# A change to a kernel

A Trainium2 kernel in raw Bass for eight cores. Each change is traced through the code before it is run; then its result is given, and at the end why.

## The inputs

From the reference program:

~~~python
D_MODEL = 1024
BATCH = 8
SEQ = 4096
DEPTH = 2
MLSTM_HEADS = 4
MLSTM_HEAD_DIM = D_MODEL // 8
MLSTM_WIDTH = MLSTM_HEADS * MLSTM_HEAD_DIM
MLSTM_CHUNK = 64
MLA_HEADS = 4
MLA_NOPE_DIM = D_MODEL // 8
MLA_ROPE_DIM = 64
MLA_V_DIM = D_MODEL // 8
MLA_Q_LORA = D_MODEL // 4
MLA_KV_LORA = D_MODEL // 8
MLA_WIDTH = MLA_HEADS * MLA_V_DIM
ROPE_THETA = 10000.0
ATTN_BLOCK = 128
POOL_WINDOWS = (2, 4, 8, 16)
POOL_GROUPS = len(POOL_WINDOWS)
POOL_GROUP_DIM = D_MODEL // POOL_GROUPS
FFN_DIM = ((8 * D_MODEL // 3 + 127) // 128) * 128
CONV_WIDTH = 3
LN_EPS = 1e-5
RMS_EPS = 1e-6
DEEPNORM_ALPHA = (2 * DEPTH) ** 0.25
DEEPNORM_BETA = (8 * DEPTH) ** -0.25
N_EVEN = (DEPTH + 1) // 2
N_ODD = DEPTH // 2
IN_SIZES = (MLSTM_WIDTH, MLSTM_WIDTH, MLSTM_WIDTH, MLSTM_WIDTH, MLSTM_HEADS, MLSTM_HEADS,
            MLA_Q_LORA, MLA_KV_LORA, MLA_ROPE_DIM)
IN_COLS = sum(IN_SIZES)
def setup_inputs(seed: int = 0) -> dict:
    key = jax.random.key(seed)
    ks = jax.random.split(key, 24)
    f32 = jnp.float32
    def nrm(k, shape, scale):
        return jax.random.normal(k, shape, f32) * scale
    x = jax.random.normal(ks[0], (BATCH, SEQ, D_MODEL), f32)
    positions = (jnp.arange(SEQ, dtype=jnp.int32)[None, :]
                 + jax.random.randint(ks[1], (BATCH, 1), 0, 1024, dtype=jnp.int32))
    v_lo = 2 * MLSTM_WIDTH
    even_w_in = nrm(ks[2], (N_EVEN, D_MODEL, IN_COLS), D_MODEL ** -0.5)
    even_w_in = even_w_in.at[..., v_lo:v_lo + MLSTM_WIDTH].multiply(DEEPNORM_BETA)
    even_b_igate = -2.0 + nrm(ks[3], (N_EVEN, MLSTM_HEADS), 0.1)
    even_b_fgate = jnp.linspace(3.0, 6.0, MLSTM_HEADS, dtype=f32)[None] + nrm(ks[4], (N_EVEN, MLSTM_HEADS), 0.1)
    even_mlstm_norm = 1.0 + nrm(ks[5], (N_EVEN, MLSTM_WIDTH), 0.05)
    even_q_norm = 1.0 + nrm(ks[6], (N_EVEN, MLA_Q_LORA), 0.05)
    even_kv_norm = 1.0 + nrm(ks[7], (N_EVEN, MLA_KV_LORA), 0.05)
    even_w_uq = nrm(ks[8], (N_EVEN, MLA_Q_LORA, MLA_HEADS * (MLA_NOPE_DIM + MLA_ROPE_DIM)), MLA_Q_LORA ** -0.5)
    w_ukv = nrm(ks[9], (N_EVEN, MLA_KV_LORA, MLA_HEADS, MLA_NOPE_DIM + MLA_V_DIM), MLA_KV_LORA ** -0.5)
    even_w_ukv = w_ukv.at[..., MLA_NOPE_DIM:].multiply(DEEPNORM_BETA).reshape(N_EVEN, MLA_KV_LORA, -1)
    even_w_out = nrm(ks[10], (N_EVEN, MLSTM_WIDTH + MLA_WIDTH, D_MODEL), DEEPNORM_BETA * (MLSTM_WIDTH + MLA_WIDTH) ** -0.5)
    odd_pool_w = nrm(ks[11], (N_ODD, POOL_GROUPS, POOL_GROUP_DIM, POOL_GROUP_DIM), DEEPNORM_BETA * POOL_GROUP_DIM ** -0.5)
    odd_layer_scale = 1.0 + nrm(ks[12], (N_ODD, D_MODEL), 0.1)
    ffn_w_up = nrm(ks[13], (DEPTH, D_MODEL, 2 * FFN_DIM), DEEPNORM_BETA * D_MODEL ** -0.5)
    ffn_conv_w = nrm(ks[14], (DEPTH, CONV_WIDTH, 2 * FFN_DIM), CONV_WIDTH ** -0.5)
    ffn_conv_b = nrm(ks[15], (DEPTH, 2 * FFN_DIM), 0.02)
    ffn_w_down = nrm(ks[16], (DEPTH, FFN_DIM, D_MODEL), DEEPNORM_BETA * FFN_DIM ** -0.5)
    ln_mix_g = 1.0 + nrm(ks[17], (DEPTH, D_MODEL), 0.05)
    ln_mix_b = nrm(ks[18], (DEPTH, D_MODEL), 0.02)
    ln_ffn_g = 1.0 + nrm(ks[19], (DEPTH, D_MODEL), 0.05)
    ln_ffn_b = nrm(ks[20], (DEPTH, D_MODEL), 0.02)
    return {"x": x, "positions": positions,
            "even_w_in": even_w_in, "even_b_igate": even_b_igate, "even_b_fgate": even_b_fgate,
            "even_mlstm_norm": even_mlstm_norm, "even_q_norm": even_q_norm, "even_kv_norm": even_kv_norm,
            "even_w_uq": even_w_uq, "even_w_ukv": even_w_ukv, "even_w_out": even_w_out,
            "odd_pool_w": odd_pool_w, "odd_layer_scale": odd_layer_scale,
            "ffn_w_up": ffn_w_up, "ffn_conv_w": ffn_conv_w, "ffn_conv_b": ffn_conv_b, "ffn_w_down": ffn_w_down,
            "ln_mix_g": ln_mix_g, "ln_mix_b": ln_mix_b, "ln_ffn_g": ln_ffn_g, "ln_ffn_b": ln_ffn_b}
~~~

## The kernel

This version passes the check below. Parts that the changes do not touch are left out, as marked.

~~~python
import numpy as np
import concourse.bass as bass
import concourse.mybir as mybir
from concourse.bass_utils import run_bass_kernel_spmd
F32 = mybir.dt.float32
BF16 = mybir.dt.bfloat16
I32 = mybir.dt.int32
ALU = mybir.AluOpType
AF = mybir.ActivationFunctionType
AX = mybir.AxisListType
D = 1024
S = 4096
FF = 2816
NT = S // 128
ALPHA = float((2 * 2) ** 0.25)
LN_EPS = 1e-5
RMS_EPS = 1e-6
ARENA_LO, ARENA_HI = 16512, 229344
SIZE = {F32: 4, BF16: 2, I32: 4}
PI = float(np.pi)
NWIN = 2696
ATT_SCALE = float(192 ** -0.5)
LNK = float(np.log(128 ** -0.5))
WIN = (2, 4, 8, 16)
CH = 1024
class Arena:
    def __init__(self, nc):
        self.nc = nc
        self.off = ARENA_LO
        self.n = 0
    def alloc(self, name, shape, dtype):
        nb = SIZE[dtype]
        for k in shape[1:]:
            nb *= k
        off = (self.off + 31) // 32 * 32
        assert off + nb <= ARENA_HI, ("SBUF overflow", name, off, nb)
        self.off = off + nb
        self.n += 1
        return self.nc.alloc_sbuf_tensor_at("%s_%d" % (name, self.n), list(shape), dtype, offset=off)
class Own:
    def __init__(self, sem):
        self.sem = sem
        self.n = 0
    def one(self):
        self.n += 1
        return 1
class Named:
    def __init__(self, **by):
        self.by = by
    def __getattr__(self, name):
        return self.by[name]
def semaphores(nc, text):
    by = {}
    for word in text.split():
        name, _, count = word.partition("*")
        by[name] = [nc.alloc_semaphore("%s%d" % (name, i)) for i in range(int(count))] if count else nc.alloc_semaphore(name)
    return Named(**by)
def interleave(gens):
    gens = [g for g in gens if g is not None]
    while gens:
        for g in list(gens):
            try:
                next(g)
            except StopIteration:
                gens.remove(g)
def meet(e, s, k):
    e.drain().then_inc(s.phase_met, 1)
    e.wait_ge(s.phase_met, 5 * k)
def mixer_memory(nc, A, ps):
# ... lines 70 to 74 left out
    m.by.update(
# ... lines 76 to 85 left out
        APT=a("APT", [128, 512], BF16), Xs=a("Xs", [128, 4, 129], F32), sq=a("sq", [128, 4, 128], F32),
# ... lines 87 to 89 left out
        PT=[a("PT", [128, 512], BF16) for _ in range(3)], y=[a("y", [128, D], BF16) for _ in range(2)],
# ... lines 91 to 102 left out
WIN_GROUPS = ((2048, 2440), (0, 512), (512, 1024), (1024, 2048))
# ... lines 104 to 166 left out
def setup_vector(v, s, own, m):
# ... lines 168 to 175 left out
    v.wait_ge(own.sem, own.n)
    v.scalar_tensor_tensor(m.ang[:], m.kf[:], -6.28125, m.ang[:], op0=ALU.mult, op1=ALU.add).then_inc(own.sem, own.one())
    v.wait_ge(own.sem, own.n)
    v.scalar_tensor_tensor(m.ang[:], m.kf[:], -float(2 * np.pi - 6.28125), m.ang[:], op0=ALU.mult,
                           op1=ALU.add).then_inc(own.sem, own.one())
    v.wait_ge(own.sem, own.n)
    v.tensor_scalar(m.r2[:], m.ang[:], PI / 2, None, op0=ALU.add).then_inc(own.sem, own.one())
    for r in (m.r2, m.ang):
        v.wait_ge(own.sem, own.n)
        v.tensor_scalar(m.kf[:], r[:], PI, None, op0=ALU.is_gt).then_inc(own.sem, own.one())
        v.wait_ge(own.sem, own.n)
        v.scalar_tensor_tensor(r[:], m.kf[:], -2 * PI, r[:], op0=ALU.mult, op1=ALU.add).then_inc(own.sem, own.one())
        v.wait_ge(own.sem, own.n)
        v.tensor_scalar(m.kf[:], r[:], -PI, None, op0=ALU.is_lt).then_inc(own.sem, own.one())
        v.wait_ge(own.sem, own.n)
        v.scalar_tensor_tensor(r[:], m.kf[:], 2 * PI, r[:], op0=ALU.mult, op1=ALU.add).then_inc(s.angle_ready, 1)
        v.wait_ge(s.angle_ready, 1 if r is m.r2 else 2)
    v.wait_ge(s.rope_weights_staged, 16 * 5)
# ... lines 194 to 214 left out
def setup_scalar(a, s, m):
    a.wait_ge(s.angle_ready, 1)
    a.activation(m.r2[:], m.r2[:], AF.Sin).then_inc(s.rope_made, 1)
    a.wait_ge(s.angle_ready, 2)
    a.activation(m.ang[:], m.ang[:], AF.Sin).then_inc(s.rope_made, 1)
    a.wait_ge(s.consts_made, 1)
BEATS = 20
USES = 22
(U_CQ, U_MS, U_QM, U_YT, U_KM, U_NUM, U_NUM1, U_GC, U_W0, U_KV, U_KV1, U_CQT, U_V, U_W1, U_KT, U_UQN, U_OG, U_UQR, U_KR,
 U_KN, U_XT, U_VU) = range(USES)
def bf(t):
    return t[:, :].bitcast(BF16)
def att_groups(i):
    return [(h, list(range(g, min(g + 4, i + 1)))) for h in range(4) for g in range(0, i + 1, 4)]
def att_base(i):
    return sum(4 * ((k + 4) // 4) for k in range(i))
def att_at(r, beat):
    if not 0 <= r - 1 < NT:
        return []
    n = len(att_groups(r - 1))
    return [k for k in range(n) if k * BEATS // n == beat]
def use_bank(m, r, k):
    return m.ps[5 + (r * USES + k) % 3]
def use_exists(r, k):
    if k in (U_MS, U_NUM, U_NUM1, U_KV, U_KV1):
        return 0 <= r - 1 < NT
    if k in (U_YT, U_W0, U_W1):
        return 0 <= r - 2 < NT
    if k == U_XT:
        return r + 1 < NT
    return 0 <= r < NT
# ... lines 246 to 294 left out
    def to_features(bank, w, cols, xT):
        for h in range(cols // 128):
            for k in range(8):
                t = e.matmul(bank[:, h * 128:(h + 1) * 128], w[:, k, h * 128:(h + 1) * 128], xT[:, k, :], start=k == 0, stop=k == 7)
        return t
    def to_tokens(bank, w, cols, xT):
        for k in range(8):
            t = e.matmul(bank[:, 0:cols], xT[:, k, :], w[:, k, 0:cols], start=k == 0, stop=k == 7)
        return t
    def x_transposes(t):
        b = t % 2
        e.wait_ge(s.xb_loaded[b], 16 * (t // 2 + 1))
        wait_bank(e, s, t - 1, U_XT)
        o = bf(use_bank(m, t - 1, U_XT))
        for k in range(8):
            i = e.transpose(o[:, k * 128:(k + 1) * 128], m.xb[b][:, k * 128:(k + 1) * 128], ident[:])
        i.then_inc(s.x_transposed, 1)
# ... lines 312 to 324 left out
    def values(i, n):
        h, kbs = att_groups(i)[n]
        g = att_base(i) + n
        acc = m.ps[h // 2][:, (h % 2) * 129:(h % 2) * 129 + 129]
        if kbs[0] == 0 and h % 2 == 0 and i:
            e.wait_ge(s.att_ready, 2 * (i - 1) + h // 2 + 1)
        e.wait_ge(s.p_ready, g + 1)
        for gi, kb in enumerate(kbs):
            t = e.matmul(acc, m.PT[g % 3][:, gi * 128:(gi + 1) * 128], m.vaug[:, kb, h, 0:129], start=kb == 0, stop=kb == i)
        t.then_inc(s.pv_summed, 1)
# ... lines 335 to 487 left out
def mixer_vector(v, s, own, m):
    def xT_copy(t):
        v.wait_ge(s.x_transposed, t + 1)
        v.tensor_copy(m.xT[t % 2][:], bf(use_bank(m, t - 1, U_XT)).rearrange("p (c t) -> p c t", c=8)).then_inc(s.xT_ready, 1)
    def project(r, beat):
        t, g, cs = r, m.gA[r % 2], m.cs[r % 2]
        if beat == 0:
            v.wait_ge(s.cq_summed, t + 1)
            if t >= 2:
                v.wait_ge(s.den_ready, t - 1)
                v.wait_ge(s.vscale_ready, t - 1)
                v.wait_ge(s.vscaled_ready, t - 1)
            v.tensor_tensor(g[:, 0:8], use_bank(m, r, U_CQ)[:, 0:8], m.bg[:], op=ALU.add).then_inc(s.gates_ready, 1)
        elif beat == 4:
            v.wait_ge(s.cq_squared, t + 1)
            v.tensor_reduce(m.gC[:, 0:1], m.csq[:, 0:256], AX.X, ALU.add).then_inc(own.sem, own.one())
            v.tensor_reduce(m.gC[:, 1:2], m.csq[:, 256:384], AX.X, ALU.add).then_inc(s.cq_sums_ready, 1)
        elif beat == 6:
            v.wait_ge(s.gates_summed, t + 1)
            v.tensor_copy(g[:, 12:20], use_bank(m, r, U_GC)[:, 0:8]).then_inc(s.gates_copied, 1)
            v.wait_ge(s.gates_copied, t + 1)
            v.tensor_tensor(g[:, 20:24], g[:, 0:4], g[:, 12:16], op=ALU.add).then_inc(s.gates_cum_ready, 1)
        elif beat == 8:
            v.wait_ge(s.cq_rms_ready, t + 1)
# ... lines 512 to 536 left out
        elif beat == 16:
# ... lines 538 to 541 left out
            v.wait_ge(s.kr_turned, t + 1)
            v.tensor_tensor(m.krT[:, t * 128:(t + 1) * 128], m.rk[:, 0, :], m.rk[:, 1, :], op=ALU.add).then_inc(s.kr_ready, 1)
        elif beat == 18:
            if t + 1 < NT:
# ... lines 546 to 550 left out
    def remember(r, beat):
# ... lines 552 to 570 left out
        elif beat == 9:
            for h in range(4):
# ... lines 573 to 577 left out
                v.scalar_tensor_tensor(m.U32[:, h, :], m.U32[:, h, :], m.ebt[(u - 1) % 3][:, h:h + 1], o, op0=ALU.mult,
                                       op1=ALU.add).then_inc(s.state_summed, 1)
        elif beat == 10:
            v.wait_ge(s.hm_squared, u + 1)
            v.tensor_reduce(gB[:, 8:12], m.sq[:], AX.X, ALU.add).then_inc(s.hm_sums_ready, 1)
        elif beat == 14:
            v.wait_ge(s.hm_rms_ready, u + 1)
# ... lines 585 to 604 left out
    def map_out(r, beat):
        w = r - 2
        xr, st = m.xr[w % 2], m.st
        if beat in (8, 11):
# ... lines 609 to 612 left out
            v.scalar_tensor_tensor(xr[:, n * 512:(n + 1) * 512], xr[:, n * 512:(n + 1) * 512], ALPHA,
                                   use_bank(m, r, U_W1 if n else U_W0)[:, :], op0=ALU.mult, op1=ALU.add).then_inc(s.mixed_ready, 1)
        elif beat == 12:
            if w:
# ... lines 617 to 623 left out
    def shift(w):
        v.wait_ge(s.mixed_scaled, w + 1)
        xr = m.xr[w % 2]
        v.tensor_tensor(xr[:], xr[:], m.gb[:, 1, :], op=ALU.add).then_inc(s.mixed_normed, 1)
    xT_copy(0)
    for r in range(NT + 2):
# ... lines 630 to 645 left out
def mixer_scalar(a, s, own, m):
    def exp_scores(i, n):
        h, kbs = att_groups(i)[n]
        g, nn = att_base(i) + n, len(kbs) * 128
        a.wait_ge(s.scores_summed, g + 1)
        if g >= 3:
            a.wait_ge(s.pv_summed, g - 2)
        a.activation(m.PT[g % 3][:, 0:nn], m.ps[2 + g % 3][:, 0:nn], AF.Exp, scale=ATT_SCALE).then_inc(s.p_ready, 1)
    def project(r, beat):
        t, g = r, m.gA[r % 2]
        if beat == 0:
# ... lines 657 to 662 left out
            a.wait_ge(own.sem, own.n)
            a.activation(g[:, 8:12], g[:, 8:12], AF.Ln, bias=m.cst[:, 0:1]).then_inc(s.softplus_ready, 1)
        elif beat == 2:
            a.wait_ge(s.qm_summed, t + 1)
# ... lines 667 to 674 left out
        elif beat == 7:
            a.wait_ge(s.gates_cum_ready, t + 1)
            a.activation(g[:, 24:28], g[:, 20:24], AF.Exp, bias=m.cst[:, 1:2]).then_inc(own.sem, own.one())
            a.activation(g[:, 28:32], g[:, 12:16], AF.Exp, scale=-1.0).then_inc(own.sem, own.one())
            if t >= 2:
# ... lines 680 to 685 left out
        elif beat == 14:
            a.wait_ge(s.og_summed, t + 1)
            a.activation(m.og[:], use_bank(m, r, U_OG)[:, :], AF.Exp, scale=-1.0).then_inc(s.og_exp_ready, 1)
            a.wait_ge(s.og_exp_ready, t + 1)
            a.activation(m.og[:], m.og[:], AF.Ln, bias=m.cst[:, 0:1]).then_inc(own.sem, own.one())
        elif beat == 15:
            a.wait_ge(own.sem, own.n)
# ... lines 693 to 699 left out
    def remember(r, beat):
        u = r - 1
        if beat == 5:
            for j in range(2):
                a.wait_ge(s.mnum_summed, 2 * u + j + 1)
                if u and j == 0:
                    a.wait_ge(s.hm_ready, u)
                a.activation(m.Xs[:, 2 * j:2 * j + 2, :].rearrange("p h d -> p (h d)"), use_bank(m, r, U_NUM + j)[:, 0:258],
                             AF.Copy).then_inc(s.mnum_ready, 1)
    def map_out(r, beat):
        w = r - 2
        if beat == 3:
            a.wait_ge(s.y_transposed, w + 1)
            a.activation(m.yT[:].rearrange("p c t -> p (c t)"), bf(use_bank(m, r, U_YT)), AF.Copy).then_inc(s.yT_ready, 1)
        elif beat == 18:
            a.wait_ge(s.mixed_rstd_ready, w + 1)
            xr = m.xr[w % 2]
            a.activation(xr[:], xr[:], AF.Identity, bias=m.st[:, 15:16], scale=m.st[:, 14:15]).then_inc(s.mixed_centred, 1)
    for r in range(NT + 2):
        u = r - 1
# ... lines 720 to 732 left out
def load_xb(p, s, m, x, t):
    if t >= 2:
        p.wait_ge(s.x_transposed, t - 1)
    p.dma_start(out=m.xb[t % 2][:], in_=x[t * 128:(t + 1) * 128, :]).then_inc(s.xb_loaded[t % 2], 16)
def mixer_pool(p, s, own, m, x, bf_weights):
    def project(r, beat):
# ... lines 739 to 748 left out
        elif beat == 5:
# ... lines 750 to 753 left out
            p.wait_ge(own.sem, own.n)
            p.tensor_scalar(gC[:, 2:4], gC[:, 2:4], RMS_EPS, None, op0=ALU.add).then_inc(own.sem, own.one())
            p.wait_ge(own.sem, own.n)
            p.tensor_tensor(gC[:, 2:4], gC[:, 2:4], m.cst[:, 2:4], op=ALU.pow).then_inc(s.cq_rms_ready, 1)
# ... lines 758 to 769 left out
        elif beat == 17:
            p.wait_ge(s.qr_turned, t + 1)
            p.wait_ge(s.og_gain_ready, t + 1)
            q = m.qT[t % 2][:, 4:8, :].rearrange("p (b k) t -> p b k t", k=2)
            p.tensor_tensor(q[0:64, :, 0, :], m.rq[0:64, 0, :, :], m.rq[0:64, 1, :, :], op=ALU.add).then_inc(own.sem, own.one())
            p.wait_ge(own.sem, own.n)
            p.tensor_tensor(q[64:128, :, 1, :], m.rq[64:128, 0, :, :], m.rq[64:128, 1, :, :], op=ALU.add).then_inc(s.qr_ready, 1)
            p.wait_ge(s.qr_ready, t + 1)
    def remember(r, beat):
# ... lines 779 to 784 left out
        elif beat == 11:
# ... lines 786 to 790 left out
            p.wait_ge(own.sem, own.n)
            p.tensor_scalar(gB[:, 16:20], gB[:, 16:20], 1.0 / 128, RMS_EPS, op0=ALU.mult, op1=ALU.add).then_inc(
                own.sem, own.one())
            p.wait_ge(own.sem, own.n)
# ... lines 795 to 805 left out
    def rstd(w):
        st = m.st
        p.wait_ge(s.mixed_var_ready, w + 1)
        p.tensor_scalar(st[:, 14:15], st[:, 13:14], LN_EPS, None, op0=ALU.add).then_inc(own.sem, own.one())
        p.wait_ge(own.sem, own.n)
        p.tensor_tensor(st[:, 14:15], st[:, 14:15], m.cst[:, 2:3], op=ALU.pow).then_inc(own.sem, own.one())
        p.wait_ge(own.sem, own.n)
        p.tensor_tensor(st[:, 15:16], st[:, 12:13], st[:, 14:15], op=ALU.mult).then_inc(own.sem, own.one())
        p.wait_ge(own.sem, own.n)
        p.tensor_scalar(st[:, 15:16], st[:, 15:16], -1.0, None, op0=ALU.mult).then_inc(s.mixed_rstd_ready, 1)
    def scale(w):
        p.wait_ge(s.mixed_centred, w + 1)
        xr = m.xr[w % 2]
        p.tensor_tensor(xr[:], xr[:], m.gb[:, 0, :], op=ALU.mult).then_inc(s.mixed_scaled, 1)
# ... lines 820 to 833 left out
    def load_cs(t):
        if t >= 2:
            q.wait_ge(s.kr_turned, t - 1)
            q.wait_ge(s.qr_turned, t - 1)
        for k in range(4):
            q.dma_start(out=m.cs[t % 2][k * 32:(k + 1) * 32], in_=tab[:, t // 8 * 32:t // 8 * 32 + 32, t % 8 * 128:t % 8 * 128 + 128].
                        rearrange("a p t -> p a t")).then_inc(s.cs_loaded[t % 2], 16)
    def load_xr(w):
        if w >= 2:
            q.wait_ge(s.mixed_stored[w % 2], 16 * (w // 2))
        q.dma_start(out=m.xr[w % 2][:], in_=x[w * 128:(w + 1) * 128, :]).then_inc(s.xr_loaded[w % 2], 16)
    def store(w):
        q.wait_ge(s.mixed_normed, w + 1)
        q.dma_start(out=x1[w * 128:(w + 1) * 128, :], in_=m.xr[w % 2][:]).then_inc(s.mixed_stored[w % 2], 16)
# ... lines 848 to 860 left out
TT = 512
NTT = S // TT
TILES = 2 * NTT
SLOTS = 44
NWD = 4
NY = 4
NXR = 7
HROWS = 25
DOWN_PLACE = {j: 26 + j for j in range(22)}
# ... lines 870 to 872 left out
LAST_NORM, LAST_SCALE, LAST_SHIFT, LAST_STORE, LAST_RELOAD = 27, 28, 30, 31, 33
TURN_AT = {15: 0, 19: 1, 25: 2, 32: 3}
BANKS = (0, 1, 2, 7)
PLACES = SLOTS * (TILES + 1)
def downs_at(g):
    tt, sl = divmod(g, SLOTS)
    return [(t, d) for t in (tt - 1, tt) if 0 <= t < TILES for d in range(44) if SLOTS * t + DOWN_PLACE[d] == g]
def step_at(g, first, tiles):
    gap = 7 if tiles is POOLED else 3
    w, r = divmod(g - SLOTS - first, SLOTS)
    return [(w, r // gap)] if r % gap == 0 and r < 4 * gap and w in tiles else []
def loaded(B):
    return 32 * (B // NXR) + 16
def stored(B):
    return 32 * (B // NXR) + 32
POOLED, LAST = range(NTT), range(NTT, TILES)
def bank_uses():
    uses = [("turn", 0, k) for k in range(4)]
    for g in range(PLACES):
        tt, sl = divmod(g, SLOTS)
        if tt < TILES:
            uses.append(("up", tt, sl))
        if tt + 1 < TILES and sl in TURN_AT:
            uses.append(("turn", tt + 1, TURN_AT[sl]))
        for kind, first in (("mapA", MAP), ("mapB", MAP + 2), ("poolA", POOL), ("poolB", POOL + 2)):
            uses += [(kind, w, k) for w, k in step_at(g, first, POOLED)]
    return uses
USE_LIST = bank_uses()
USE_AT = {u: n for n, u in enumerate(USE_LIST)}
def shared_bank(f, *use):
    return f.ps[BANKS[USE_AT[use] % 4]]
def wait_shared_bank(e, s, *use):
# ... lines 905 to 907 left out
    kind, tt, k = USE_LIST[n]
    if kind == "up":
        e.wait_ge(s.conv_summed, tt * 44 + k + 1)
    elif kind == "turn":
        e.wait_ge(s.fxT_ready, 4 * tt + k + 1)
# ... lines 913 to 927 left out
        hT=a("hT", [128, HROWS, TT], BF16), xT=[a("xT", [128, 8, TT], BF16) for _ in range(2)],
        wd=[a("wd", [128, 2, 512], BF16) for _ in range(NWD)], xb=[a("xb", [128, D], BF16) for _ in range(2)],
        y=[a("y", [128, TT], F32) for _ in range(NY)], nb=[a("nb", [128, D], BF16) for _ in range(2)],
        pT=a("pT", [128, 8, 128], BF16), hal=a("hal", [128, 44, 2], F32), H=a("H", [128, 44, 2], F32),
        ht=a("ht", [128, 2, 11], F32), st=a("st", [128, NXR, 16], F32), st2=a("st2", [128, NXR, 16], F32),
        mhalf=a("mhalf", [128, 1], F32), gcol=a("gcol", [128, 8], F32))
    xr0 = A.off
    f.by["xr"] = [a("xr", [128, D], F32) for _ in range(NXR)]
    end = A.off
    A.off = xr0
    f.by.update(stg=a("stg", [128, 8, 256], F32), lsb=a("lsb", [128, D], F32), idf=a("idf", [128, 128], F32),
                tmp=a("tmp", [128, 128], F32), rcn=a("rcn", [128, 128], F32), rci=a("rci", [128, 128], I32),
                brs=a("brs", [128, 512], F32), brm=a("brm", [128, 512], BF16))
    assert A.off <= end
    A.off = end
    return f
def trunk_tensor(e, s, f, c):
    def transposes(tt, k):
        m = 4 * tt + k
        e.wait_ge(s.xbs_loaded[m % 2], 16 * (m // 2 + 1))
        wait_shared_bank(e, s, "turn", tt, k)
        o = bf(shared_bank(f, "turn", tt, k))
        for q in range(8):
            t = e.transpose(o[:, q * 128:(q + 1) * 128], f.xb[m % 2][:, q * 128:(q + 1) * 128], c.ident[:])
        t.then_inc(s.fx_transposed, 1)
    def up(tt, sl):
        j, half = divmod(sl, 2)
        if tt % NTT == 0 and sl % 4 == 0:
            e.wait_ge(s.wup_loaded[j // 2], 64 * (tt // NTT + 1))
        if sl == 0:
            e.wait_ge(s.fxT_ready, 4 * (tt + 1))
        wait_shared_bank(e, s, "up", tt, sl)
        jj = j + 22 * half
        for q in range(8):
            t = e.matmul(shared_bank(f, "up", tt, sl)[:, :], f.wup[:, q, jj * 128:(jj + 1) * 128], f.xT[tt % 2][:, q, :],
                         start=q == 0, stop=q == 7)
        t.then_inc(s.up_summed, 1)
    def down(tt, d):
        n, j = divmod(d, 22)
        g = tt * 22 + d // 2
        if n == 0:
            e.wait_ge(s.h_ready, 22 * tt + j + 1)
        if d % 2 == 0:
            e.wait_ge(s.wd_loaded[g % NWD], 16 * (g // NWD + 1))
        for k in range(4):
            if j == 0 and (tt or n):
                e.wait_ge(s.down_added, 8 * tt + 4 * n + k - 3)
            t = e.matmul(f.ps[3 + k][:, :], f.hT[:, (tt * 22 + j) % HROWS, k * 128:(k + 1) * 128], f.wd[g % NWD][:, d % 2, :],
                         start=j == 0, stop=j == 21)
            if j == 21 and k < 3:
                t.then_inc(s.down_summed, 1)
        t.then_inc(s.down_done, 1)
    def pool(w, k, half):
        B = 4 * w + k
        use = ("poolB" if half else "poolA", w, k)
        wait_shared_bank(e, s, *use)
        e.wait_ge(s.n_ready, B + 1)
        W = f.Wc if B else f.Wc0
        for j in range(4 * half, 4 * half + 4):
            o = shared_bank(f, *use)[:, (j % 4) * 128:(j % 4 + 1) * 128]
            t = e.matmul(o, f.nb[B % 2][:, j * 128:(j + 1) * 128], W[:, j // 2, :], start=True, stop=B == 0)
            if B:
                t = e.matmul(o, f.nb[(B - 1) % 2][:, j * 128:(j + 1) * 128], f.Wp[:, j // 2, :], start=False, stop=True)
        t.then_inc(s.pool_summed, 1)
    def pool_map(w, k, half):
        B = 4 * w + k
        use = ("mapB" if half else "mapA", w, k)
        wait_shared_bank(e, s, *use)
        e.wait_ge(s.pT_ready, 2 * B + 2)
        o = shared_bank(f, *use)
        e.matmul(o[:, :], f.ones[:], f.brow[:, half * 512:(half + 1) * 512], start=True, stop=False)
        for g in (2 * half, 2 * half + 1):
            for q in range(2):
                t = e.matmul(o[:, (g % 2) * 256:(g % 2 + 1) * 256], f.pT[:, 2 * g + q, :], f.pw[:, 2 * g + q, :], start=False,
                             stop=2 * (g % 2) + q == 3)
        t.then_inc(s.pool_mapped, 1)
    for k in range(4):
        transposes(0, k)
    for g in range(PLACES):
        tt, sl = divmod(g, SLOTS)
        if tt < TILES:
            up(tt, sl)
        for t, d in downs_at(g):
            down(t, d)
        if tt + 1 < TILES and sl in TURN_AT:
            transposes(tt + 1, TURN_AT[sl])
        if tt == 1 and sl == 28:
            e.wait_ge(s.windows_ready, 4)
            e.wait_ge(s.pool_weights_ready, 2)
        for half in range(2):
            for w, k in step_at(g, MAP + 2 * half, POOLED):
                pool_map(w, k, half)
        for half in range(2):
            for w, k in step_at(g, POOL + 2 * half, POOLED):
                pool(w, k, half)
def trunk_scalar(a, s, f):
    def xT_copy(tt, k):
        a.wait_ge(s.fx_transposed, 4 * tt + k + 1)
        a.activation(f.xT[tt % 2][:, :, k * 128:(k + 1) * 128], bf(shared_bank(f, "turn", tt, k)).rearrange("p (c t) -> p c t", c=8),
                     AF.Copy).then_inc(s.fxT_ready, 1)
    def tap2(i):
        tt, sl = divmod(i, 44)
        j, half = divmod(sl, 2)
        jj = j + 22 * half
        p, y, cw = shared_bank(f, "up", tt, sl), f.y[i % NY], f.cw[tt // NTT]
        if sl in (0, 22):
            a.wait_ge(s.halo_taken, 2 * tt + 1 + sl // 22)
        a.wait_ge(s.up_summed, i + 1)
        if i >= NY:
            a.wait_ge(s.h_ready, (i - NY) // 2 + 1)
        a.activation(f.hal[:, jj, :], p[:, TT - 2:TT], AF.Copy)
        a.activation(y[:], p[:, :], AF.Identity, bias=cw[:, jj, 3:4], scale=cw[:, jj, 2:3]).then_inc(s.tap2_ready, 1)
        a.wait_ge(s.tap2_ready, i + 1)
        a.activation(y[:, 0:1], y[:, 0:1], AF.Identity, bias=f.H[:, jj, 0:1])
        a.activation(y[:, 1:2], y[:, 1:2], AF.Identity, bias=f.H[:, jj, 1:2]).then_inc(s.edges_ready, 1)
    def silu(i):
        y = f.y[i % NY]
        a.wait_ge(s.conv_summed, i + 1)
        a.activation(y[:], y[:], AF.Silu).then_inc(s.silu_ready, 1)
    def normalize_half(w, k):
        B = 4 * w + k
        st = f.st
        a.wait_ge(s.frstd_ready, B + 1)
        if B:
            a.wait_ge(s.pool_summed, 2 * B)
        a.activation(f.nb[B % 2][:], f.xr[B % NXR][:], AF.Identity, bias=st[:, B % NXR, 15:16], scale=st[:, B % NXR, 14:15]).then_inc(
            s.n_ready, 1)
    def normalize(w, k):
        B = 4 * w + k
        z, st = f.xr[B % NXR], f.st
        if w < NTT:
            a.wait_ge(s.n_ready, B + 1)
        else:
            a.wait_ge(s.frstd_ready, B + 1)
        a.activation(z[:], z[:], AF.Identity, bias=st[:, B % NXR, 15:16], scale=st[:, B % NXR, 14:15]).then_inc(s.fz_centred, 1)
    def pT_copy(w, k, half):
        B = 4 * w + k
        a.wait_ge(s.pool_summed, 2 * B + half + 1)
        if B:
            a.wait_ge(s.pool_mapped, 2 * B)
        o = shared_bank(f, "poolB" if half else "poolA", w, k)
        a.activation(f.pT[:, 4 * half:4 * half + 4, :].rearrange("p c t -> p (c t)"), o[:, :], AF.Copy).then_inc(s.pT_ready, 1)
    def normalize_pooled(w, k):
        B = 4 * w + k
        z, st = f.xr[B % NXR], f.st2
        a.wait_ge(s.prstd_ready, B + 1)
        a.activation(z[:], z[:], AF.Identity, bias=st[:, B % NXR, 15:16], scale=st[:, B % NXR, 14:15]).then_inc(s.pz_centred, 1)
    a.wait_ge(s.cw_loaded, 32)
    for k in range(4):
        xT_copy(0, k)
    for g in range(PLACES):
        tt, sl = divmod(g, SLOTS)
        i = g - 1
        if 0 <= i < TILES * 44:
            tap2(i)
            if i % 2 == 1:
                silu(i - 1)
        if tt + 1 < TILES and sl - 1 in TURN_AT:
            xT_copy(tt + 1, TURN_AT[sl - 1])
        for w, k in step_at(g, HALF, POOLED):
            normalize_half(w, k)
        for w, k in step_at(g, NORM, POOLED) + step_at(g, LAST_NORM, LAST):
            normalize(w, k)
        for half in range(2):
            for w, k in step_at(g, TURNED + 2 * half, POOLED):
                pT_copy(w, k, half)
        for w, k in step_at(g, NORM2, POOLED):
            normalize_pooled(w, k)
def trunk_vector(v, s, own, f):
    def taps_and_gate(i):
        tt, sl = divmod(i, 44)
        j, half = divmod(sl, 2)
        jj = j + 22 * half
        y = f.y[i % NY]
        if i < TILES * 44:
            p, cw = shared_bank(f, "up", tt, sl), f.cw[tt // NTT]
            v.wait_ge(s.tap2_ready, i + 1)
            v.scalar_tensor_tensor(y[:, 2:TT], p[:, 0:TT - 2], cw[:, jj, 0:1], y[:, 2:TT], op0=ALU.mult, op1=ALU.add).then_inc(
                own.sem, own.one())
            tap0 = own.n
        if i % 2 == 0 and i >= 2:
            gate(i // 2 - 1)
        if i < TILES * 44:
            v.wait_ge(s.edges_ready, i + 1)
            v.wait_ge(own.sem, tap0)
            v.scalar_tensor_tensor(y[:, 1:TT], p[:, 0:TT - 1], cw[:, jj, 1:2], y[:, 1:TT], op0=ALU.mult, op1=ALU.add).then_inc(
                s.conv_summed, 1)
    def gate(m):
        yg, yv = f.y[(2 * m) % NY], f.y[(2 * m + 1) % NY]
        v.wait_ge(s.silu_ready, m + 1)
        v.wait_ge(s.conv_summed, 2 * m + 2)
        if m >= HROWS:
            t, j = divmod(m - HROWS, 22)
            v.wait_ge(s.down_done, 44 * t + 22 + j + 1)
        v.tensor_tensor(f.hT[:, m % HROWS, :], yg[:], yv[:], op=ALU.mult).then_inc(s.h_ready, 1)
    def residual(tt, n, k):
        B = 4 * tt + k
        z = f.xr[B % NXR]
        if n == 0:
            v.wait_ge(s.xr_moved[B % NXR], loaded(B))
        if k < 3:
            v.wait_ge(s.down_summed, 6 * tt + 3 * n + k + 1)
        else:
            v.wait_ge(s.down_done, 44 * tt + 22 * (n + 1))
        v.scalar_tensor_tensor(z[:, n * 512:(n + 1) * 512], z[:, n * 512:(n + 1) * 512], ALPHA, f.ps[3 + k][:, :],
                               op0=ALU.mult, op1=ALU.add).then_inc(s.down_added, 1)
    def stats(tt, n, k):
        B = 4 * tt + k
        z, st = f.xr[B % NXR], f.st[:, B % NXR, :]
        if n == 0 and B >= NXR:
            v.wait_ge(s.fz_centred, B - NXR + 1)
        v.wait_ge(s.down_added, 8 * tt + 4 * n + k + 1)
        v.bn_stats(st[:, 6 * n:6 * n + 6], z[:, n * 512:(n + 1) * 512]).then_inc(own.sem, own.one())
        if n:
            v.wait_ge(own.sem, own.n)
            v.bn_aggr(st[:, 12:14], st[:, 0:12]).then_inc(s.fvar_ready, 1)
    def add_pooled(w, k, half):
        B = 4 * w + k
        z = f.xr[B % NXR][:, half * 512:(half + 1) * 512]
        v.wait_ge(s.fz_scaled, B + 1)
        v.wait_ge(s.pool_mapped, 2 * B + half + 1)
        v.tensor_tensor(z, z, shared_bank(f, "mapB" if half else "mapA", w, k)[:, :], op=ALU.add).then_inc(s.pool_added, 1)
    def stats_pooled(w, k, half):
        B = 4 * w + k
        z, st = f.xr[B % NXR], f.st2[:, B % NXR, :]
        if half == 0 and B >= NXR:
            v.wait_ge(s.pz_centred, B - NXR + 1)
        v.wait_ge(s.pool_added, 2 * B + half + 1)
        v.bn_stats(st[:, 6 * half:6 * half + 6], z[:, half * 512:(half + 1) * 512]).then_inc(own.sem, own.one())
        if half:
            v.wait_ge(own.sem, own.n)
            v.bn_aggr(st[:, 12:14], st[:, 0:12]).then_inc(s.pvar_ready, 1)
    def shift(w, k):
        B = 4 * w + k
        z = f.xr[B % NXR]
        if B == 4 * NTT:
            v.wait_ge(s.shift_loaded, 32)
        if w < NTT:
            v.wait_ge(s.pz_scaled, B + 1)
        else:
            v.wait_ge(s.fz_scaled, B + 1)
        v.tensor_tensor(z[:], z[:], f.shift[:], op=ALU.add).then_inc(s.fnormed, 1)
    def window_inverse(g):
        v.wait_ge(s.window_count_ready, g + 1)
        v.reciprocal(f.rcn[:], f.rcn[:]).then_inc(s.window_inverse_ready, 1)
    def pool_weight(j):
        if j == 0:
            v.wait_ge(s.stage_loaded, 16 * 4)
        w = v.scalar_tensor_tensor(f.pw[:, j, :], f.stg[:, j, :], f.gcol[:, j:j + 1], f.lsb[:, (j // 2) * 256:(j // 2 + 1) * 256],
                                   op0=ALU.mult, op1=ALU.mult)
        w.then_inc(s.pool_weights_ready if j == 7 else own.sem, 1 if j == 7 else own.one())
    def shift_rows(half):
        b, r, mid = f.shift[:, half * 512:(half + 1) * 512], f.brs, f.brm
        row = f.brow[:, half * 512:(half + 1) * 512]
        v.tensor_scalar(b, b, ALPHA, None, op0=ALU.mult).then_inc(own.sem, own.one())
        v.wait_ge(own.sem, own.n)
        v.tensor_copy(row, b).then_inc(own.sem, own.one())
        v.wait_ge(own.sem, own.n)
        v.tensor_tensor(r[:], b, row, op=ALU.subtract).then_inc(own.sem, own.one())
        v.wait_ge(own.sem, own.n)
        v.tensor_copy(mid[:], r[:]).then_inc(own.sem, own.one())
        v.wait_ge(own.sem, own.n)
        v.tensor_tensor(r[:], r[:], mid[:], op=ALU.subtract).then_inc(own.sem, own.one())
        v.tensor_copy(row[32:64, :], mid[32:64, :]).then_inc(own.sem, own.one())
        v.wait_ge(own.sem, own.n)
        done = v.tensor_copy(row[64:96, :], r[64:96, :])
        done.then_inc(s.pool_weights_ready if half else own.sem, 1 if half else own.one())
    v.wait_ge(s.cw_loaded, 32)
    for g in range(PLACES):
        tt, sl = divmod(g, SLOTS)
        i = g - 1
        if 0 <= i <= TILES * 44:
            taps_and_gate(i)
        if tt == 0:
            if 8 <= sl < 12:
                window_inverse(sl - 8)
            if 14 <= sl < 22:
                pool_weight(sl - 14)
            if sl in (24, 28):
                shift_rows((sl - 24) // 4)
        if tt >= 1:
            if 4 <= sl < 8:
                residual(tt - 1, 0, sl - 4)
            if sl in (9, 10, 11, 12):
                stats(tt - 1, 0, sl - 9)
            if 23 <= sl < 27:
                residual(tt - 1, 1, sl - 23)
        for w, k in step_at(g, STATS, POOLED) + step_at(g, STATS, LAST):
            stats(w, 1, k)
# ... lines 1217 to 1226 left out
def trunk_pool(p, s, own, f, x_in, x_mid):
    def load(m):
        if m >= 4 * TILES:
            return
        if m >= 2:
            p.wait_ge(s.fx_transposed, m - 1)
        L, b = divmod(m, 4 * NTT)
        if L:
            p.wait_ge(s.xr_moved[b % NXR], stored(b))
        p.dma_start(out=f.xb[m % 2][:], in_=(x_mid if L else x_in)[b * 128:(b + 1) * 128, :]).then_inc(s.xbs_loaded[m % 2], 16)
    def halo(tt, b):
# ... lines 1238 to 1241 left out
        if tt:
            p.wait_ge(s.conv_summed, (tt - 1) * 44 + 22 * (b + 1))
        if tt % NTT == 0:
            p.memset(Hv[:, :, lo:hi, :], 0.0).then_inc(s.halo_taken, 1)
        else:
            p.tensor_tensor(Hv[:, :, lo:hi, 0], halv[:, :, lo:hi, 1], cwv[:, :, lo:hi, 1], op=ALU.mult).then_inc(own.sem, own.one())
            p.tensor_tensor(f.ht[:, :, :], halv[:, :, lo:hi, 0], cwv[:, :, lo:hi, 0], op=ALU.mult).then_inc(own.sem, own.one())
            p.tensor_tensor(Hv[:, :, lo:hi, 1], halv[:, :, lo:hi, 1], cwv[:, :, lo:hi, 0], op=ALU.mult).then_inc(own.sem, own.one())
            p.wait_ge(own.sem, own.n)
            p.tensor_tensor(Hv[:, :, lo:hi, 0], Hv[:, :, lo:hi, 0], f.ht[:, :, :], op=ALU.add).then_inc(s.halo_taken, 1)
        p.wait_ge(s.halo_taken, 2 * tt + b + 1)
    def rstd(st, ready, value, done):
        p.wait_ge(ready, value)
        p.tensor_scalar(st[:, 14:15], st[:, 13:14], LN_EPS, None, op0=ALU.add).then_inc(own.sem, own.one())
        p.wait_ge(own.sem, own.n)
        p.tensor_tensor(st[:, 14:15], st[:, 14:15], f.mhalf[:], op=ALU.pow).then_inc(own.sem, own.one())
        p.wait_ge(own.sem, own.n)
        p.tensor_tensor(st[:, 15:16], st[:, 12:13], st[:, 14:15], op=ALU.mult).then_inc(own.sem, own.one())
        p.wait_ge(own.sem, own.n)
        p.tensor_scalar(st[:, 15:16], st[:, 15:16], -1.0, None, op0=ALU.mult).then_inc(done, 1)
    def scale(w, k):
        B = 4 * w + k
        z = f.xr[B % NXR]
        p.wait_ge(s.fz_centred, B + 1)
        if B == 4 * NTT:
            p.wait_ge(s.gain_loaded, 48)
        p.tensor_tensor(z[:], z[:], f.gain[0][:], op=ALU.mult).then_inc(s.fz_scaled, 1)
    def scale_pooled(w, k):
        B = 4 * w + k
        z = f.xr[B % NXR]
        p.wait_ge(s.pz_centred, B + 1)
        p.tensor_tensor(z[:], z[:], f.gain[1][:], op=ALU.mult).then_inc(s.pz_scaled, 1)
    def keep(t, pattern, cm, base, op):
        p.wait_ge(own.sem, own.n)
        p.affine_select(out=t, in_=t, compare_op=op, fill=0.0, base=base, pattern=pattern, channel_multiplier=cm).then_inc(
            own.sem, own.one())
# ... lines 1278 to 1304 left out
    for q in (0, 32, 64):
        p.memset(f.ones[q:q + 1, :], 1.0).then_inc(own.sem, own.one())
        p.wait_ge(own.sem, own.n)
    p.wait_ge(s.cw_loaded, 32)
    halo(0, 0)
    halo(0, 1)
# ... lines 1311 to 1313 left out
    keep(f.idf[:], [[-1, 128]], 1, 0, ALU.is_equal)
    p.wait_ge(own.sem, own.n)
    for g, w in enumerate(WIN):
        windows(g, w)
    p.wait_ge(s.gain_loaded, 32)
    p.tensor_scalar(f.gain[0][:], f.gain[0][:], ALPHA, None, op0=ALU.mult).then_inc(own.sem, own.one())
    p.wait_ge(own.sem, own.n)
    for g in range(PLACES):
        tt, sl = divmod(g, SLOTS)
        if sl == 0 and 1 <= tt < TILES:
            halo(tt, 1)
        if sl == 24 and tt + 1 < TILES:
            halo(tt + 1, 0)
        if sl - 1 in TURN_AT:
            load(4 * tt + TURN_AT[sl - 1] + 6)
        for w, k in step_at(g, RSTD, POOLED) + step_at(g, RSTD, LAST):
            B = 4 * w + k
            rstd(f.st[:, B % NXR, :], s.fvar_ready, B + 1, s.frstd_ready)
        for w, k in step_at(g, SCALE, POOLED) + step_at(g, LAST_SCALE, LAST):
            scale(w, k)
        for w, k in step_at(g, RSTD2, POOLED):
            B = 4 * w + k
            rstd(f.st2[:, B % NXR, :], s.pvar_ready, B + 1, s.prstd_ready)
        for w, k in step_at(g, SCALE2, POOLED):
            scale_pooled(w, k)
def load_up(q, s, f, w_up, j):
    w_up_v = w_up.rearrange("(c p) (h j n) -> p c h j n", p=128, h=2, j=22)
    wv = f.wup[:, :, :].rearrange("p c (h j n) -> p c h j n", h=2, j=22)
    for h in range(2):
        q.dma_start(out=wv[:, :, h, j, :], in_=w_up_v[:, :, h, j, :]).then_inc(s.wup_loaded[j // 2], 16)
def trunk_sync(q, s, f, x_in, x_mid, x_out, prm, pool, w_up, wdn):
    wdv = [w.rearrange("(j b p) (n c) -> n j p b c", p=128, b=2, n=2) for w in wdn]
    def load_down(g):
        if g >= NWD:
            q.wait_ge(s.down_done, 2 * (g - NWD) + 2)
        tt, r = divmod(g, 22)
        n, jp = divmod(r, 11)
        q.dma_start(out=f.wd[g % NWD][:], in_=wdv[tt // NTT][n, jp]).then_inc(s.wd_loaded[g % NWD], 16)
    def load_x(B):
        if B >= NXR:
            q.wait_ge(s.xr_moved[B % NXR], stored(B - NXR))
        L, b = divmod(B, 4 * NTT)
        if L:
            q.wait_ge(s.xr_moved[b % NXR], stored(b))
        q.dma_start(out=f.xr[B % NXR][:], in_=(x_mid if L else x_in)[b * 128:(b + 1) * 128, :]).then_inc(s.xr_moved[B % NXR], 16)
    def store(B):
        L, b = divmod(B, 4 * NTT)
        q.wait_ge(s.fnormed, B + 1)
        q.dma_start(out=(x_out if L else x_mid)[b * 128:(b + 1) * 128, :], in_=f.xr[B % NXR][:]).then_inc(
            s.xr_moved[B % NXR], 16)
    for l in range(2):
        q.dma_start(out=f.cw[l][:], in_=prm[l].cwb).then_inc(s.cw_loaded, 16)
    for j in range(4):
        load_up(q, s, f, w_up[0], j)
    q.dma_start(out=f.stg[:], in_=pool.pool_w.rearrange("g (cc p) d -> p (g cc) d", p=128)).then_inc(s.stage_loaded, 16)
    q.dma_start(out=f.lsb[:], in_=pool.lscale.partition_broadcast(128)).then_inc(s.stage_loaded, 16)
    q.dma_start(out=f.gcol[:], in_=pool.gcol).then_inc(s.stage_loaded, 16)
    q.dma_start(out=f.shift[:], in_=prm[0].b.partition_broadcast(128)).then_inc(s.stage_loaded, 16)
    q.dma_start(out=f.gain[0][:], in_=prm[0].g.partition_broadcast(128)).then_inc(s.gain_loaded, 16)
    q.dma_start(out=f.gain[1][:], in_=pool.ln_g.partition_broadcast(128)).then_inc(s.gain_loaded, 16)
    for j in range(4, 22):
        load_up(q, s, f, w_up[0], j)
    for g in range(NWD):
        load_down(g)
    q.wait_ge(s.windows_ready, 4)
    q.wait_ge(s.pool_weights_ready, 2)
    q.dma_start(out=f.shift[:], in_=pool.ln_b.partition_broadcast(128)).then_inc(s.shift_loaded, 16)
    q.wait_ge(s.shift_loaded, 16)
    for B in range(NXR):
        load_x(B)
    for g in range(26, PLACES):
        tt, sl = divmod(g, SLOTS)
        for t, d in downs_at(g - 1):
            if d % 2 == 1 and t * 22 + d // 2 + NWD < TILES * 22:
                load_down(t * 22 + d // 2 + NWD)
        if tt == NTT - 1 and sl % 2 == 0 and sl:
            q.wait_ge(s.up_summed, g)
            load_up(q, s, f, w_up[1], sl // 2 - 1)
        if tt == NTT and sl == 0:
            q.wait_ge(s.up_summed, g)
            load_up(q, s, f, w_up[1], 21)
        for w, k in step_at(g, STORE, POOLED) + step_at(g, LAST_STORE, LAST):
            store(4 * w + k)
        for w, k in step_at(g, RELOAD, POOLED) + step_at(g, LAST_RELOAD, LAST):
            if 4 * w + k + NXR < 4 * TILES:
                load_x(4 * w + k + NXR)
        if tt == NTT + 1 and sl == 12:
            q.wait_ge(s.fz_scaled, 4 * NTT)
            q.dma_start(out=f.gain[0][:], in_=prm[1].g.partition_broadcast(128)).then_inc(s.gain_loaded, 16)
        if tt == NTT + 1 and sl == 24:
            q.wait_ge(s.fnormed, 4 * NTT)
            q.dma_start(out=f.shift[:], in_=prm[1].b.partition_broadcast(128)).then_inc(s.shift_loaded, 16)
    for k in range(NXR):
        q.wait_ge(s.xr_moved[k], 32 * ((4 * TILES - k + NXR - 1) // NXR))
SEMAPHORES = """phase_met own_vector own_scalar own_pool
ident_made consts_made win_loaded*4 wout_loaded rope_weights_staged weights_scaled mixer_consts_loaded
pos_loaded angle_ready rope_made rope_stored
xb_loaded*2 cs_loaded*2 x_transposed xT_ready qm_summed qm_ready km_summed km_ready kr_summed kr_turned kr_ready ktok_summed
ktok_ready vm_summed og_summed og_exp_ready og_ready og_gain_ready cq_summed cq_ready cq_squared cq_sums_ready gates_ready
softplus_ready gates_summed gates_copied gates_cum_ready decay_ready cq_rms_ready cqn_ready cq_transposed cqT_ready qn_summed
qn_ready qr_summed qr_turned qr_ready kn_summed kn_ready v_summed v_ready
mscores_summed ascore_ready vscaled_ready vscale_ready mnum_summed mnum_ready kv_summed state_summed state_ready den_ready
hm_squared hm_sums_ready hm_rms_ready hm_ready
xr_loaded*2 scores_summed p_ready pv_summed att_ready y_transposed yT_ready wout_summed mixed_ready mixed_var_ready
mixed_rstd_ready mixed_centred mixed_scaled mixed_normed mixed_stored*2 ffn_weights_cast
wup_loaded*11 wd_loaded*4 up_summed halo_taken tap2_ready edges_ready conv_summed silu_ready h_ready cw_loaded gain_loaded shift_loaded
stage_loaded xr_moved*7 xbs_loaded*2 down_summed down_done down_added fvar_ready frstd_ready fz_centred fz_scaled fnormed
fx_transposed fxT_ready n_ready pool_summed pT_ready pool_mapped pool_added pvar_ready prstd_ready pz_centred
pz_scaled windows_ready window_count_ready window_inverse_ready pool_weights_ready"""
def build_full():
    nc = bass.Bass("TRN2", target_bir_lowering=False)
    def ein(name, shape, dtype=F32):
        return nc.dram_tensor(name, list(shape), dtype, kind="ExternalInput").ap()
    def scratch(name, shape, dtype=F32):
        return nc.dram_tensor(name, list(shape), dtype, kind="Internal").ap()
    x = ein("x", [S, D])
    prmA = Named(pos=ein("pos", [S], I32), w_in=ein("w_in", [D, 2504]), bgate=ein("bgate", [8]), mnorm=ein("mnorm", [512]),
                 qnorm=ein("qnorm", [128, 2]), kvnorm=ein("kvnorm", [128, 1]), w_uq=ein("w_uq", [256, 768]),
                 w_ukv=ein("w_ukv", [128, 1024]), w_out=ein("w_out", [D, D]), rope_freq=ein("rope_freq", [128, 1]),
                 ln_g=ein("ln_mix_g0", [D]), ln_b=ein("ln_mix_b0", [D]))
    ffn = [Named(w_up=ein("w_up%d" % l, [D, 2 * FF]), cwb=ein("cwb%d" % l, [128, 44, 4]), w_dn=ein("w_dn%d" % l, [FF, D]),
                 g=ein("ln_ffn_g%d" % l, [D]), b=ein("ln_ffn_b%d" % l, [D])) for l in range(2)]
    prmC = Named(pool_w=ein("pool_w", [4, 256, 256]), gcol=ein("gcol", [128, 8]), lscale=ein("lscale", [D]), ln_g=ein("ln_mix_g1", [D]),
                 ln_b=ein("ln_mix_b1", [D]))
    out = nc.dram_tensor("out", [S, D], F32, kind="ExternalOutput").ap()
    x1, x3 = (scratch("x%d" % k, [S, D]) for k in (1, 3))
    tab = scratch("ropetab", [2, 128, CH])
    wup_bf = [scratch("wup%d_bf" % l, [D, 2 * FF], BF16) for l in range(2)]
    wdn_bf = [scratch("wdn%d_bf" % l, [FF, D], BF16) for l in range(2)]
    bf_weights = []
    for l in range(2):
        bf_weights += [(wup_bf[l][k * 128:(k + 1) * 128, :], ffn[l].w_up[k * 128:(k + 1) * 128, :]) for k in range(8)]
        bf_weights += [(wdn_bf[l][k * 704:(k + 1) * 704, :], ffn[l].w_dn[k * 704:(k + 1) * 704, :]) for k in range(4)]
    A = Arena(nc)
    ps = [nc.alloc_psum_tensor("psb%d" % i, [128, 512], F32) for i in range(8)]
    c = Named(ident=A.alloc("ident", [128, 128], BF16), eps=A.alloc("eps", [128, 2], F32))
    low = A.off
    ma = mixer_memory(nc, A, ps)
    A.off = low
    f = trunk_memory(A, ps)
    s = semaphores(nc, SEMAPHORES)
    with nc.Block() as block:
        @block.tensor
        def _(e):
            mixer_tensor(e, s, ma, c)
            meet(e, s, 1)
            trunk_tensor(e, s, f, c)
        @block.scalar
        def _(a):
            own = Own(s.own_scalar)
            setup_scalar(a, s, ma)
            mixer_scalar(a, s, own, ma)
            meet(a, s, 1)
            trunk_scalar(a, s, f)
        @block.vector
        def _(v):
            own = Own(s.own_vector)
            setup_vector(v, s, own, ma)
            mixer_vector(v, s, own, ma)
            meet(v, s, 1)
            trunk_vector(v, s, own, f)
        @block.gpsimd
        def _(p):
            own = Own(s.own_pool)
            setup_pool(p, s, own, ma, c, prmA, lambda t: load_xb(p, s, ma, x, t))
            mixer_pool(p, s, own, ma, x, bf_weights)
            meet(p, s, 1)
            trunk_pool(p, s, own, f, x1, x3)
        @block.sync
        def _(q):
            setup_sync(q, s, ma, prmA, tab)
            mixer_sync(q, s, ma, x, x1, tab)
            meet(q, s, 1)
            trunk_sync(q, s, f, x1, x3, out, ffn, prmC, wup_bf, wdn_bf)
    return nc
def host_cwb(conv_w, conv_b):
    a = np.concatenate([conv_w, conv_b[None, :]], axis=0)
    return np.ascontiguousarray(a.reshape(4, 44, 128).transpose(2, 1, 0))
def host_inputs(inp, bi):
    f32 = np.float32
    m = {}
    m["x"] = np.ascontiguousarray(inp["x"][bi])
    m["pos"] = np.ascontiguousarray(inp["positions"][bi]).astype(np.int32)
    m["w_in"] = np.ascontiguousarray(inp["even_w_in"][0])
    m["bgate"] = np.concatenate([inp["even_b_igate"][0], inp["even_b_fgate"][0]]).astype(f32)
    m["mnorm"] = np.ascontiguousarray(inp["even_mlstm_norm"][0])
    m["qnorm"] = np.ascontiguousarray(inp["even_q_norm"][0].reshape(2, 128).T)
    m["kvnorm"] = np.ascontiguousarray(inp["even_kv_norm"][0].reshape(128, 1))
    m["w_uq"] = np.ascontiguousarray(inp["even_w_uq"][0])
    m["w_ukv"] = np.ascontiguousarray(inp["even_w_ukv"][0])
    m["w_out"] = np.ascontiguousarray(inp["even_w_out"][0])
    m["rope_freq"] = (f32(10000.0) ** (-(np.arange(128) % 32).astype(f32) * f32(2) / f32(64))).astype(f32).reshape(128, 1)
    m["ln_mix_g0"] = np.ascontiguousarray(inp["ln_mix_g"][0])
    m["ln_mix_b0"] = np.ascontiguousarray(inp["ln_mix_b"][0])
    m["ln_mix_g1"] = np.ascontiguousarray(inp["ln_mix_g"][1])
    m["ln_mix_b1"] = np.ascontiguousarray(inp["ln_mix_b"][1])
    for l in range(2):
        m["w_up%d" % l] = np.ascontiguousarray(inp["ffn_w_up"][l])
        m["cwb%d" % l] = host_cwb(inp["ffn_conv_w"][l], inp["ffn_conv_b"][l])
        m["w_dn%d" % l] = np.ascontiguousarray(inp["ffn_w_down"][l])
        m["ln_ffn_g%d" % l] = np.ascontiguousarray(inp["ln_ffn_g"][l])
        m["ln_ffn_b%d" % l] = np.ascontiguousarray(inp["ln_ffn_b"][l])
    m["pool_w"] = np.ascontiguousarray(inp["odd_pool_w"][0])
    m["gcol"] = np.ascontiguousarray(inp["ln_ffn_g"][0].reshape(8, 128).T)
    m["lscale"] = np.ascontiguousarray(inp["odd_layer_scale"][0])
    return m
_CACHE = {}
def kernel(**inputs):
    inp = {k: np.asarray(v) for k, v in inputs.items()}
    if "nc" not in _CACHE:
        _CACHE["nc"] = build_full()
    nc = _CACHE["nc"]
    in_maps = [host_inputs(inp, bi) for bi in range(8)]
    res = run_bass_kernel_spmd(nc, in_maps, core_ids=list(range(8)))
    return np.stack([np.asarray(r["out"]) for r in res.results], axis=0).astype(np.float32)
~~~

## The check

Each version is built for the chip and then run in the instruction-level simulator with its race detector on. The run must end, and the outputs must be finite and agree with the reference within bounds. A version can fail by a data race, a semaphore race, a deadlock, NaN or inf, wrong values, a read of memory that it has not written, or a refusal by the build. The simulator fills memory that was never written with NaN and refuses most reads of bytes that still belong to an earlier tile. The race detector takes semaphore waits and drains, with what follows from them, as order. Queue order serves between TensorE's matmuls and transposes, except in the row-tile case below; on another engine it does not order a compute instruction's write after an earlier compute instruction's read, whatever the distance. It also counts as data races, when nothing orders them, two engines on one PSUM bank and 32-partition quadrant, reads included; two matmuls from different row tiles of one tiling mode into one bank and quadrant; and two Pool instructions in which different Q7 cores both read or both write the same 16 partitions, the cores being counted from each operand's start partition. A wait on an engine's compute instruction covers its earlier compute instructions. Most reads of SBUF or PSUM bytes last written under another tensor's name are refused, padding included.

## Change 1, to the kernel above

~~~diff
--- before.py
+++ after.py
@@ -1037,9 +1037,6 @@
             a.wait_ge(s.h_ready, (i - NY) // 2 + 1)
         a.activation(f.hal[:, jj, :], p[:, TT - 2:TT], AF.Copy)
         a.activation(y[:], p[:, :], AF.Identity, bias=cw[:, jj, 3:4], scale=cw[:, jj, 2:3]).then_inc(s.tap2_ready, 1)
-        a.wait_ge(s.tap2_ready, i + 1)
-        a.activation(y[:, 0:1], y[:, 0:1], AF.Identity, bias=f.H[:, jj, 0:1])
-        a.activation(y[:, 1:2], y[:, 1:2], AF.Identity, bias=f.H[:, jj, 1:2]).then_inc(s.edges_ready, 1)
     def silu(i):
         y = f.y[i % NY]
         a.wait_ge(s.conv_summed, i + 1)
@@ -1102,13 +1099,15 @@
         if i < TILES * 44:
             p, cw = shared_bank(f, "up", tt, sl), f.cw[tt // NTT]
             v.wait_ge(s.tap2_ready, i + 1)
+            if sl in (0, 22):
+                v.wait_ge(s.halo_taken, 2 * tt + 1 + sl // 22)
+            v.tensor_tensor(y[:, 0:2], y[:, 0:2], f.H[:, jj, :], op=ALU.add).then_inc(own.sem, own.one())
             v.scalar_tensor_tensor(y[:, 2:TT], p[:, 0:TT - 2], cw[:, jj, 0:1], y[:, 2:TT], op0=ALU.mult, op1=ALU.add).then_inc(
                 own.sem, own.one())
             tap0 = own.n
         if i % 2 == 0 and i >= 2:
             gate(i // 2 - 1)
         if i < TILES * 44:
-            v.wait_ge(s.edges_ready, i + 1)
             v.wait_ge(own.sem, tap0)
             v.scalar_tensor_tensor(y[:, 1:TT], p[:, 0:TT - 1], cw[:, jj, 1:2], y[:, 1:TT], op0=ALU.mult, op1=ALU.add).then_inc(
                 s.conv_summed, 1)
@@ -1416,7 +1415,7 @@
 hm_squared hm_sums_ready hm_rms_ready hm_ready
 xr_loaded*2 scores_summed p_ready pv_summed att_ready y_transposed yT_ready wout_summed mixed_ready mixed_var_ready
 mixed_rstd_ready mixed_centred mixed_scaled mixed_normed mixed_stored*2 ffn_weights_cast
-wup_loaded*11 wd_loaded*4 up_summed halo_taken tap2_ready edges_ready conv_summed silu_ready h_ready cw_loaded gain_loaded shift_loaded
+wup_loaded*11 wd_loaded*4 up_summed halo_taken tap2_ready conv_summed silu_ready h_ready cw_loaded gain_loaded shift_loaded
 stage_loaded xr_moved*7 xbs_loaded*2 down_summed down_done down_added fvar_ready frstd_ready fz_centred fz_scaled fnormed
 fx_transposed fxT_ready n_ready pool_summed pT_ready pool_mapped pool_added pvar_ready prstd_ready pz_centred
 pz_scaled windows_ready window_count_ready window_inverse_ready pool_weights_ready"""
~~~

### Trace

1. Hunks, in order.
 - `tap2`: removes the ScalarE wait on `tap2_ready` and the two one-column ACTIVATEs that add `f.H[:, jj, 0:1]` and `f.H[:, jj, 1:2]` into `y[:, 0:1]` and `y[:, 1:2]`, together with the `edges_ready` increment.
 - `taps_and_gate`, first part: adds a VectorE wait on `halo_taken` at `sl` 0 and 22, and a `tensor_tensor` add of `f.H[:, jj, :]` into `y[:, 0:2]`, incrementing `own.sem`.
 - `taps_and_gate`, second part: removes the `edges_ready` wait.
 - `SEMAPHORES`: removes `edges_ready`.

2. Operands. `f.H` is [128, 44, 2] F32, so `f.H[:, jj, :]` is [128, 2]. `y[:, 0:2]` is [128, 2] F32 in SBUF. Both inputs start at partition 0, so the different-quadrant rule of the Trainium skill's VectorE page is not touched. Input and output are the identical range. No PSUM operand is involved. The operation is legal, and the arithmetic equals the old one: y0 + H0 and y1 + H1 in fp32.

3. Does the new add see ScalarE's `y`? `v.wait_ge(s.tap2_ready, i + 1)` stands directly before it, and the increment sits on the full-width ACTIVATE. For i=0 the value is 1, for i=100 it is 101, for i=703 it is 704. One increment is made per `tap2`, so the counts match.

4. Does the later tap see the add? `scalar_tensor_tensor(y[:, 1:TT], ...)` reads column 1, which the add writes. The Trainium skill's VectorE page says same-engine read-after-write needs a semaphore. `own.one()` is taken for the add (count n+1) and for tap 0 (n+2), and `tap0 = own.n` is n+2. `v.wait_ge(own.sem, tap0)` needs both increments, so it covers columns 0 to 511. The add and tap 0 write disjoint columns, 0:2 and 2:512. `gate` between them takes no `own` count. Closed by that wait.

5. Does column 0 reach its readers? The last tap does not write column 0. `silu(i)` waits `conv_summed` i+1, whose instruction follows the add and its wait. `gate(m)` waits `conv_summed` 2m+2, for m=0 value 2. Both cover the add.

6. Is H written before the add? Pool increments `halo_taken` once per `halo(tt, b)`, in the order (0,0), (0,1), (1,0), and so on. VectorE waits 2·tt+1 at `sl` 0 and 2·tt+2 at `sl` 22: tile 0 gives 1 and 2, tile 8 gives 17 and 18, tile 15 gives 31 and 32. Slots 0..21 use j 0..10 in both halves, and 22..43 use j 11..21. The `lo`, `hi` and view lines are left out; the printed `f.ht` width of 11 fits them, and the old ACTIVATEs used the same values.

7. Can Pool overwrite H while VectorE reads it? `halo(tt, b)` waits `conv_summed` (tt-1)·44+22(b+1). For tt=1, b=0 that is 22, set by i=21, after all adds on j 0..10. For b=1 it is 44. VectorE's add precedes each of those increments, so the reads are covered. The reader moved from ScalarE to VectorE, and the semaphore belongs to VectorE.

8. Does removing `edges_ready` lose an order for `f.hal`? ScalarE writes `hal` before the `tap2_ready` ACTIVATE; VectorE waits for that, then increments `conv_summed`, on which Pool waits before reading `hal`. The reverse direction keeps ScalarE's `halo_taken` wait at `sl` 0 and 22. Closed.

9. Does removing ScalarE's own wait expose `y` or a bank? The next write of the same slot is `tap2(i+4)`, which waits `h_ready` i//2+1, the gate that consumes slot i. For i=4 it is `h_ready` 1, after `gate(0)` reading slots 0 and 1. `silu` is behind `conv_summed`. In PSUM, ScalarE's two reads of `p` end at `tap2_ready` before VectorE reads `p`; TensorE's reuse waits `conv_summed`. No new bank access exists.

10. Could the new VectorE wait deadlock? `tap2` at the same i already waits the identical `halo_taken` value before it raises `tap2_ready`, which VectorE waits for first. The new wait is therefore always satisfied when reached. At the final trip i=704 the guard `i < TILES * 44` skips it, and only `gate(351)` runs.

11. Is `edges_ready` still named anywhere? No printed line names it after the diff. Some trunk lines are left out, but its only printed producer and consumer are removed together.

12. Forecast. No fault is found. The riskiest new access is VectorE's in-place update of `y[:, 0:2]` followed by the read of column 1; `v.wait_ge(own.sem, tap0)` closes it, and `halo`'s `conv_summed` wait closes the moved H read. The version should pass.

Verdict before the run: it passes the check (chance of passing: 94 in 100).

### Result

The version passed the check. It also gave the right result on a Trainium2 chip.

## Why change 1 passed

A near version failed with a data race:

~~~text
RaceCondition: Single-core race (core 0)
WRITE(hal_100_142) without proper synchronization with prior op READ(hal_100_142) which is Pool instruction #805, but this WRITE is only synchronized with Pool instructions through #800.
Prior Instruction I-44814 :  PL TensorTensor out=[dt.float32@H_101_143_set+1:[[88, 128], [44, 2], [2, 11]]] in=[dt.float32@hal_100_142_set+1:[[88, 128], [44, 2], [2, 11]], dt.float32@cw_73_115_set:[[176, 128], [88, 2], [4, 11]]] op=AluOpType.mult  update:S[own_pool]++1
Current Instruction I-29899 : ACT Activation out=[dt.float32@hal_100_142_set:[[88, 128], [1, 2]]] in=[dt.float32@psb0_set+510:[[512, 128], [1, 2]], 0, 1, 0] func=ActivationFunctionType.Copy 
~~~

From that version to this one:

~~~diff
--- before.py
+++ after.py
@@ -1031,4 +1031,6 @@
         jj = j + 22 * half
         p, y, cw = shared_bank(f, "up", tt, sl), f.y[i % NY], f.cw[tt // NTT]
+        if sl in (0, 22):
+            a.wait_ge(s.halo_taken, 2 * tt + 1 + sl // 22)
         a.wait_ge(s.up_summed, i + 1)
         if i >= NY:
~~~

The change moves the `H` add from ScalarE to VectorE, so ScalarE's `halo_taken` wait in `tap2` no longer guards a read of `f.H` and looks spare. It still guards `f.hal`: Pool's `halo(tt, b)` reads the last tile's tails there, and `tap2` overwrites them with `a.activation(f.hal[:, jj, :], p[:, TT - 2:TT], AF.Copy)`. The kept line is `a.wait_ge(s.halo_taken, 2 * tt + 1 + sl // 22)`, and in a halo that reads `hal`, Pool raises `halo_taken` only after its `own.sem` wait on the three multiplies.

The near version lacks exactly that wait. Its message names Pool I-44814, which reads `hal` at element 1 and writes `H` at element 1 with rows 0 to 10: the third multiply of a `halo(tt, 0)`. The other side is ScalarE I-29899, writing `hal` from element 0, so `jj` = 0 and `sl` = 0. VectorE's own `halo_taken` wait comes after its `tap2_ready` wait, so after this `hal` write, and cannot order it; ScalarE was synchronized through Pool #800, short of #805. The tile is likely 1, the first whose halo reads `hal`. The rule, a write after another engine's read needs a semaphore path, comes from the message and the check.

The moved add itself is held by `v.wait_ge(own.sem, tap0)`.

The trace in hindsight. The forecast was right. Step 8 decided it: "The reverse direction keeps ScalarE's `halo_taken` wait at `sl` 0 and 22" is the very wait whose absence raced in the near version. The "i=4" in step 9 numbers the writing `tap2`, which the step's formula calls i+4. The counts recompute: `halo_taken` 1, 2, 17, 18, 31, 32; `conv_summed` 22 from i=21; `gate(351)` at i=704. Step 6 rested partly on the left-out `lo`, `hi` lines, and step 11 on unseen trunk lines; the pass settles both for this build, and the message's 11-row operand agrees with the width used in step 6. The chip's right result is a separate run and agrees. Step 12 named the in-place update of `y[:, 0:2]` and the read of column 1 after it as riskiest, while the closest break was the `hal` write that step 8 closed.

To carry over. When a read moves to another engine, check what else the old engine's wait protected before treating it as spare: here it also ordered ScalarE's overwrite of `f.hal` after Pool's reads.
